# A change to a kernel

A Trainium2 kernel in raw Bass. Each change is traced through the code before it is run; then its result is given, and at the end why.

## The inputs

From the reference program:

~~~python
D_MODEL = 1024
BATCH = 1
SEQ = 256
DEPTH = 2
N_HEADS = 16
N_KV_HEADS = 4
HEAD_DIM = D_MODEL // N_HEADS
GROUP = N_HEADS // N_KV_HEADS
QKV_DIM = (N_HEADS + 2 * N_KV_HEADS) * HEAD_DIM
ROT_DIM = HEAD_DIM // 4
ROPE_THETA = 500000.0
MOBA_BLOCK = 256
MOBA_TOPK = 3
MOBA_QCHUNK = 16
SWA_WINDOW = 128
D_FF = 3584
N_EXPERTS = 8
TOP_K = 2
PLE_DIM = 256
LN_EPS = 1e-5
N_EVEN = (DEPTH + 1) // 2
N_ODD = DEPTH // 2
DN_HEADS = 4
DN_HEAD_DIM = 128
DN_WIDTH = DN_HEADS * DN_HEAD_DIM
DN_CONV = 4
DN_CHUNK = 64
SWA_HEADS = 8
SWA_HEAD_DIM = 64
SWA_WIDTH = SWA_HEADS * SWA_HEAD_DIM
DILATED_CONFIGS = ((128, 1), (512, 4), (2048, 16))
ATTN_BLOCK = 128
ROPE_DIM = SWA_HEAD_DIM // 4
D_MIX = DN_WIDTH + SWA_WIDTH
IN_SPLITS = (3 * DN_WIDTH, DN_WIDTH, DN_HEADS, DN_HEADS, SWA_WIDTH, SWA_WIDTH, SWA_WIDTH)
IN_WIDTH = sum(IN_SPLITS)
D_FF_2 = 2816
FFN_CONV = 3
NORM_EPS = 1e-6
_drawn_inputs = setup_inputs
def setup_inputs(seed=0):
    out = dict(first_inputs(seed))
    for name, value in second_inputs(seed + 1).items():
        if name != "x":
            out[name + "_2"] = value
    return out
def setup_inputs(seed=0):
    import zlib
    import numpy as np
    out = dict(_drawn_inputs(seed))
    spreads = {}
    factors = {'sinks': 5.671, 'post_ffn_norm_2': 3.32}
    for name, (base, spread) in spreads.items():
        noise = np.random.default_rng([zlib.crc32(name.encode()), seed]).standard_normal(out[name].shape)
        drawn = base * np.exp(spread * noise) if base else spread * noise
        out[name] = __import__('jax').numpy.asarray(drawn.astype(out[name].dtype))
    for name, factor in factors.items():
        out[name] = (out[name] * factor).astype(out[name].dtype)
    return out
~~~

## The kernel

This version passes the check below. Parts that the changes do not touch are left out, as marked.

~~~python
from contextlib import ExitStack
import numpy as np
import concourse.bass as bass
from concourse import mybir
F32R = mybir.dt.float32r
F32 = mybir.dt.float32
I32 = mybir.dt.int32
ALU = mybir.AluOpType
ACT = mybir.ActivationFunctionType
AXX = mybir.AxisListType.X
P = 128
S = 256
NT = S // P
DM = 1024
KC = DM // P
# ... lines 16 to 19 left out
NE = 8
UNIT = 2048
WARM_START, WARM_LN, WARM_RMS = 4, 2, 4
RAW = 6
SPLIT = 3
# ... lines 25 to 40 left out
def masks():
# ... lines 42 to 45 left out
    def both(rule):
# ... lines 47 to 60 left out
def constants():
# ... lines 62 to 82 left out
    at, cols, n = {}, [], 0
    for name, a in parts.items():
        a = np.asarray(a, dtype=np.float32)
        at[name] = (n, a.shape[1])
        n += a.shape[1]
        cols.append(a)
    return np.ascontiguousarray(np.concatenate(cols, axis=1)), at
# ... lines 90 to 111 left out
class Event:
# ... lines 113 to 119 left out
    def mark(self, *key):
        self.n += self.step or 1
        if self.ev.marked is not None:
            self.ev.marked[self] = self.ev.marked.get(self, 0) + (self.step or 1)
            self.ev.plan.in_loop.add((self.name, key))
        self.ev.plan.value[self.name, key] = self.n
        return self.sem, self.step
# ... lines 127 to 139 left out
    def first(self):
# ... lines 141 to 153 left out
    def mark(self, *key):
        use = 1
        for before, n in self.ev.plan.opens.get(self.name, ()):
            if before < self.ev.seen:
                use = max(use, n)
        self.ev.plan.value[self.name, key] = use
        if self.ev.marked is not None:
            self.ev.plan.in_loop.add((self.name, key))
        return self.sem, 1
def build_program(nc, A, plan, debug=None):
    cst_np, cst_at = constants()
    NC = cst_np.shape[1]
    with ExitStack() as ctx:
        def sb(name, shape, dt=F32):
            return ctx.enter_context(nc.sbuf_tensor(name, shape, dt))
        raw = sb("raw", [P, RAW, UNIT])
        w_hi = sb("w_hi", [P, SPLIT, UNIT], F32R)
        w_lo = sb("w_lo", [P, SPLIT, UNIT], F32R)
# ... lines 172 to 183 stand in the diff
        pos_i = sb("pos_i", [P, NT], I32)
        flag_i = sb("flag_i", [P, 1], I32)
        ARENA = 10240
        arena = sb("arena", [P, ARENA])
# ... lines 188 to 203 left out
        Rf = R[:, :, :].rearrange("p t d -> p (t d)")
# ... lines 205 to 224 left out
        ffn = carve(0, [("sg", (2, 2, S)), ("cbg", (2, 2, S)), ("cbv", (2, 2, S)), ("gg", (2, 2, S)), ("h", (2, 2, S)),
                        ("sum", (2, 2, S)), ("cor", (2, 2, S))])
# ... lines 227 to 237 left out
        bank = [ctx.enter_context(nc.psum_tensor(f"bank{b}", [P, 512], F32)) for b in range(8)]
# ... lines 239 to 280 left out
        wr_s = [sb(f"wr_{part}", [P, KC, NE], F32R) for part in ("hi", "lo")]
        wba_s = sb("wba_hi_lo", [P, 2, KC, 16], F32R)
# ... lines 283 to 291 left out
            E.groups = Groups(ev, "groups", 1)
# ... lines 293 to 300 left out
        M = events("")
# ... lines 302 to 314 left out
        xs_ready = ev.new("xT_split")
# ... lines 316 to 331 left out
        def turn_before(event, *key):
            sem, v = event.at(*key)
            return sem, v - plan.per.get(event.name, 0)
        wo_halves = [("wo", t, nb, 2 * nb + t, (nb, t)) for nb in range(2) for t in range(NT)]
        y_halves = [("y", t, nb, 2 * t + nb, (t, nb)) for t in range(NT) for nb in range(2)]
        def stream_order():
            for L in range(4):
# ... lines 339 to 346 left out
                else:
                    n = FFN_STEPS[L]
                    gu, dw, pre = ("wu_ffn_gu", "wu_ffn_d", ()) if L == 0 else ("wu_up", "wu_down", (L - 2,))
# ... lines 350 to 360 left out
        def expert_order():
            def gu(f):
# ... lines 363 to 385 left out
        after = expert_base + NE * TURN
# ... lines 387 to 413 left out
        def split_hi(E, ac, i):
            src = wait_loaded(E, ac, i)
# ... lines 416 to 443 left out
        def _(sp):
# ... lines 445 to 467 left out
            def load_first():
                for n, (i, a, b) in enumerate(PIECES):
                    cols = slice(a % 4 * 512, (b - 1) % 4 * 512 + 512)
# ... lines 471 to 477 left out
            for key, arr, idx in stream_order():
# ... lines 479 to 512 left out
                src = A[arr][idx] if len(idx) > 1 else A[arr][idx[0]]
                sp.dma_start(raw[:, i % RAW, :], src).then_inc(*M.loaded[i % RAW].mark())
# ... lines 515 to 521 left out
        def _(gp):
            def load(*loads):
                for dst, src, key in loads:
                    gp.dma_start(dst, src).then_inc(*params.mark())
                for dst, src, key in loads:
                    plan.value[params.name, key] = params.n
            def load_vec(v):
                s = v % VSLOTS
                if v >= VSLOTS:
                    old = v - VSLOTS
                    if old >= 8:
                        gp.wait_ge(*x_ready.at(2, "mix" if old == 8 else "ffn", 1))
                    elif old % 2 == 0:
                        gp.wait_ge(*vec_used.at(old))
                    else:
                        gp.wait_ge(*x_ready.at(old // 4, "mix" if old % 4 == 1 else "ffn", 1))
# ... lines 538 to 548 left out
            gp.wait_ge(*M.loaded[1].first())
# ... lines 550 to 592 left out
            def rope_late(L):
                gp.wait_ge(*angles_done.at("cos"))
                for t in range(NT):
                    gp.wait_ge(*M.free[2 + t].at("qkv", L, 1, t))
# ... lines 597 to 604 left out
                    nc.gpsimd.tensor_tensor(x1, tm[0], tm[1], ALU.subtract).then_inc(*pool_products.mark())
# ... lines 606 to 639 left out
        def _(pe):
# ... lines 641 to 645 left out
            def turn_tile(stage, t, ready, scaled=False, half=None):
                pe.wait_ge(*(half or ready)(t))
                for g in range(2):
# ... lines 649 to 651 left out
                    for c in range(4):
                        dst, src = o[:, c * P:(c + 1) * P], X[:, t, (4 * g + c) * P:(4 * g + c + 1) * P]
# ... lines 654 to 657 left out
                    mm.then_inc(*M.groups.mark("tx", stage, t, g))
            def tile_ready(stage, t, parts=range(2)):
                for g in parts:
                    if stage[0] < 2:
                        pe.wait_ge(*M.free[turn_bank(stage, t, g)].at("xT", stage, t, g))
                    else:
                        pe.wait_ge(*xs_ready.at(stage, t, g))
# ... lines 665 to 676 left out
            def mm3(o, l, r, first, last, lone=True, lcols=slice(None), rcols=slice(None)):
                for n, (i, j) in enumerate(((0, 0), (0, 1), (1, 0))):
                    mm = nc.tensor.matmul(o, l[i], r[j], start=(first and n == 0), stop=(last and n == 2),
                                          skip_group_check=not lone)
                return mm
            def part(name, L, units, n, lhs, b0, i, t, chunks=range(4)):
                key = (units, L, 2 * n + i)
                u = unit(M, pe, key)
                o = open_bank(M, b0 + t) if i == 0 and chunks[0] == 0 else bank[b0 + t]
                for kc in (4 * i + c for c in chunks):
                    mm = mm3(o[:, :], [a[:, kc, t * P:(t + 1) * P] for a in lhs],
                             [w[:, (kc % 4) * 512:(kc % 4 + 1) * 512] for w in u], kc == 0, kc == KC - 1)
                if chunks[-1] < 3:
                    return
                last = (name, L, n, t) if i else ("unit",) + key
                if i or t:
                    mm.then_inc(*M.groups.mark(*last))
                if t:
                    released(M, unit_at[key], *last)
            def first_parts():
                for n, (i, a, b) in enumerate(PIECES):
                    key = ("qkv", 0, 4 + i)
                    pe.wait_ge(*xs_ready.at("first", n))
                    pe.wait_ge(*(M.lo.at("unit", i) if n in LAST_PIECE else first_lo.at(n)))
                    for t in range(NT):
# ... lines 702 to 708 stand in the diff
                            mm.then_inc(*M.groups.mark(*last))
                    if n in LAST_PIECE:
                        released(M, unit_at[key], *last)
            def third_part(t):
                key = ("qkv", 0, 0)
                o = open_bank(M, t)
                if t == 0:
                    pe.wait_ge(*first_lo.at(len(PIECES)))
                for kc in range(4):
# ... lines 718 to 728 stand in the diff
                        for t in range(NT):
                            tile_ready(stage, t, (i,))
                    u = unit(M, pe, key)
                    for half in range(2):
                        for m in range(2):
                            b = 4 + 2 * half + m
                            o = open_bank(M, b) if i == 0 else bank[b]
                            both = o[:, :].rearrange("p (a n) -> p a n", a=2)
                            for kc in range(4 * i, 4 * i + 4):
# ... lines 738 to 744 stand in the diff
                    name = ("gu", L, s, 1) if i else ("unit", "gu", L, s, 0)
# ... lines 746 to 752 stand in the diff
                        for m in range(2):
# ... lines 754 to 760 stand in the diff
                        mm.then_inc(*M.groups.mark(*name_a))
                        released(M, unit_at[key], *name_a)
                    else:
                        released(M, unit_at[key], *names_b[1])
            def scores(L, p, kc, qT=att["qT"], kT=att["kT"]):
# ... lines 766 to 805 left out
            def mixer(L):
# ... lines 807 to 810 left out
                stage = (L, "in")
                if L == 0:
# ... lines 813 to 843 stand in the diff
                    if i < 8:
                        scores(L, i, i // 2)
                    if i == 8:
                        out_ready(L, range(2))
                        part("wo", L, "wo", 0, aT, 0, 0, 0, range(2))
# ... lines 849 to 859 left out
            def out_projection(L, late):
                part("wo", L, "wo", 1, aT, 2, 0, 0)
                if L < 2:
                    part("wo", L, "wo", 1, aT, 2, 0, 1)
                out_ready(L, late)
                part("wo", L, "wo", 0, aT, 0, 1, 0)
                part("wo", L, "wo", 1, aT, 2, 1, 0)
                if L >= 2:
                    part("wo", L, "wo", 1, aT, 2, 0, 1)
                part("wo", L, "wo", 0, aT, 0, 1, 1)
                part("wo", L, "wo", 1, aT, 2, 1, 1)
# ... lines 871 to 886 stand in the diff
                    if i == 4:
                        for t in range(NT):
                            pe.wait_ge(*M.free[t].at("oT", L, t))
                        part("wo", L, "wo", 0, aT, 0, 0, 0, range(1))
# ... lines 891 to 894 left out
                    if i >= 4 and i < 6:
                        part("wo", L, "wo", 0, aT, 0, 0, i - 4, range(1, 4) if i == 4 else range(4))
                out_projection(L, range(4))
            def dense_ffn(L):
                n = FFN_STEPS[L]
                def gate_up(s):
                    if s < n - 2:
# ... lines 902 to 908 stand in the diff
                    pe.wait_ge(*hidden.at(L, s))
                    for t in tiles:
                        for nb in range(2):
                            o = open_bank(M, 2 * t + nb) if s == 0 else bank[2 * t + nb]
                            for m in range(2):
                                c0 = m * DM + nb * 512
                                mm = mm3(o[:, :], [a[:, s % 2, m, t * P:(t + 1) * P] for a in hT],
                                         [w[:, c0:c0 + 512] for w in d], s == 0 and m == 0, s == n - 1 and m == 1)
# ... lines 917 to 932 left out
            def router():
                pe.wait_ge(*wsmall.at("wr"))
                o = open_bank(M, 0)
                for kc in range(KC):
# ... lines 937 to 943 stand in the diff
                for t in range(NT):
                    mm = nc.tensor.transpose(o[:, t * NE:(t + 1) * NE], moe["lgT"][0:NE, t * P:(t + 1) * P], ident[0:NE, 0:NE])
# ... lines 946 to 949 left out
                nc.tensor.matmul(o[:, 0:NE], C("before"), memb[:, 0, :], start=True, stop=True)
                nc.tensor.matmul(o[:, NE:2 * NE], ones, memb[:, 0, :], start=True, stop=False)
                nc.tensor.matmul(o[:, NE:2 * NE], C("before"), memb[:, 1, :], start=False, stop=True)
# ... lines 953 to 965 left out
            def gathered(E, tag, which):
                for g in range(2):
                    pe.wait_ge(*E.free[2 + g].at(tag, which, "xe", g))
# ... lines 969 to 975 left out
            def experts(E, tag, base):
# ... lines 977 to 997 left out
                def down(f):
                    o = [open_bank(E, nb) if f == 0 else bank[nb] for nb in range(2)]
                    for i in range(2):
# ... lines 1001 to 1004 left out
                        for nb in range(2):
                            for c in range(2):
                                cc = 2 * i + c
                                c0 = c * DM + nb * 512
# ... lines 1009 to 1025 left out
            def delta(L):
# ... lines 1027 to 1032 left out
                def turn_feature(c0, t):
                    return lambda dst, h: nc.tensor.transpose(dst, dn["cv"][:, c0 + h, t * P:(t + 1) * P], ident)
                def rows_of(col, t):
                    return lambda dst, h: nc.tensor.transpose(dst, col[:, t, h:h + 1].to_broadcast([P, P]), ident)
                def lengths(name, src, b):
                    o = open_bank(M, b)
                    for t in range(NT):
                        for h in range(DN_H):
                            c = t * DN_H + h
# ... lines 1042 to 1048 stand in the diff
                    open_bank(M, j)
                project(1, 0, (0,))
# ... lines 1051 to 1059 stand in the diff
                pe.wait_ge(*M.free[6].at("ba", L))
                o = open_bank(M, 7)
                for t in range(NT):
# ... lines 1063 to 1078 left out
                for j in range(2):
                    open_bank(M, j)
                project(2, 0)
# ... lines 1082 to 1091 stand in the diff
                                                                lambda h: dn["kb"][:, h, t * P:(t + 1) * P]))
                for t in range(NT):
                    heads(open_bank(M, 6 + t), "kq", t, product(lambda h: dn["cv"][:, DN_H + h, t * P:(t + 1) * P],
                                                                lambda h: dn["cv"][:, h, t * P:(t + 1) * P]))
                def of_level(n, name, t, b, pair):
                    o = open_bank(M, b)
# ... lines 1098 to 1108 stand in the diff
                    for t in range(NT):
                        pe.wait_ge(*inverse.at(L, n, "LT", t))
                        pe.wait_ge(*(M.free[t].at("lv", L, 0, "X", t) if n == 1 else M.free[2 + t].at("lv", L, n - 1, "D", t)))
                        of_level(n, "X", t, t, lambda dst, i: nc.tensor.matmul(dst, dn["LT"][:, i, :], dn["D"][:, i, :], start=True, stop=True))
# ... lines 1113 to 1119 stand in the diff
                            pe.wait_ge(*M.free[4 + t].at("lv", L, n - 1, "DT", t))
                        if n < LEVELS - 1:
                            of_level(n, "D", t, 2 + t, lambda dst, i: nc.tensor.matmul(dst, dn["DT"][:, i, :], dn["Xl"][:, i, :], start=True, stop=True))
                        else:
                            of_level(n, "DT", t, 6 + t, lambda dst, i: nc.tensor.matmul(dst, dn["Xl"][:, i, :], dn["DT"][:, i, :], start=True, stop=True))
                    if n == 2:
# ... lines 1126 to 1132 stand in the diff
                    pe.wait_ge(*M.free[6 + t].at("kn", L, t))
                for t in range(NT):
# ... lines 1135 to 1176 left out
            def embeddings(L, nb):
                u = wait_loaded(M, pe, unit_at["pp", L])
                pe.wait_ge(*params.at("pT", L))
                for t in range(NT):
                    o = open_bank(M, 4 + 2 * nb + t)
                    for kc in range(2):
                        mm = nc.tensor.matmul(o[:, :], pT[:, kc, t * P:(t + 1) * P],
                                              u[:, kc * DM + nb * 512:kc * DM + (nb + 1) * 512],
                                              start=(kc == 0), stop=(kc == 1))
# ... lines 1186 to 1188 left out
            def embedding_gate(L):
                stage = (L, "ffn")
# ... lines 1191 to 1197 stand in the diff
                    idle_products(3, 512, 512)
                turn_tile(stage, 0, ready, half=(lambda t: x_half.at(L, "ffn", t)) if L else None)
# ... lines 1200 to 1203 left out
                tile_ready(stage, 0, (0,))
# ... lines 1205 to 1223 left out
                turn_tile((L, "mix"), 0, lambda t: x_ready.at(L, "mix", t))
                keep_warm(WARM_LN, 6)
                turn_tile((L, "mix"), 1, lambda t: x_ready.at(L, "mix", t), half=lambda t: x_half.at(L, "mix", t))
# ... lines 1227 to 1249 left out
            for L in range(2, 4):
                def enter(which, t):
# ... lines 1252 to 1258 stand in the diff
                if L == 3:
                    idle_products(7, 512, 256)
# ... lines 1261 to 1272 left out
        def _(ac):
# ... lines 1274 to 1277 left out
            def copy_T(stage, L, t):
                for g in range(2):
                    b = turn_bank(stage, t, g)
                    if L < 2:
                        ac.wait_ge(*M.groups.at("tx", stage, t, g))
                        src = bank[b][:, :].rearrange("p (c n) -> p c n", n=P)
# ... lines 1284 to 1290 stand in the diff
                    ac.wait_ge(*M.groups.at(name, L, n, t))
                    nc.scalar.activation(dst[:, t, :], bank[b0 + t][:, :], ACT.Copy, scale=scale) \
                        .then_inc(*M.free[b0 + t].mark(name, L, n, t))
            def copy_heads(L, key, banks, dst):
                for t in range(NT):
                    ac.wait_ge(*M.groups.at("qkT", L, t, key))
                    nc.scalar.copy(dst[:, :, t * P:(t + 1) * P], bank[banks + t][:, :].rearrange("p (c n) -> p c n", n=P)) \
                        .then_inc(*M.free[banks + t].mark("qkT", L, t, key))
            def exps(L, p):
# ... lines 1300 to 1304 left out
                for e in range(2):
                    for q, (a, b, at) in enumerate(TILES):
                        cols = slice(at, at + b - a + (L == 1))
# ... lines 1308 to 1310 left out
            def turned(L, p):
                for e in range(2):
# ... lines 1313 to 1315 left out
                    nc.scalar.copy(att["pt"][:, e, :], bank[6 + e][:, 0:384]).then_inc(*M.free[6 + e].mark("pt", L, 2 * p + e))
            def heads_out(L, p, out0):
                ac.wait_ge(*M.groups.at("pv", L, p))
                nc.scalar.copy(aT[0][:, out0 + p, :], bank[2 + p % 2][:, 0:S]).then_inc(*M.act.mark("aT", L, p))
            def mixer(L):
                def block(n, b0, tiles=range(NT)):
                    block_out("qkv", L, n, b0, att["qn"][:, :, n * 512:(n + 1) * 512], DH ** -0.5 if n < 2 else 1.0, tiles)
# ... lines 1323 to 1371 left out
            def root(L, which, t, src, scale, eps):
                ac.wait_ge(*stats.at(L, which, t))
                nc.scalar.activation(sd[:, t:t + 1], src, ACT.Sqrt, bias=eps, scale=scale).then_inc(*rooted.mark(L, which, t))
# ... lines 1375 to 1401 left out
            def corrections(L, s, half):
                ac.wait_ge(*M.groups.at("gu", L, s, half))
# ... lines 1404 to 1412 left out
            def dense_act(L):
                n = FFN_STEPS[L]
                for s in range(n):
                    b = 4 + 2 * (s % 2)
                    walk("gu", L, s, 0)
                    if L == 0:
# ... lines 1419 to 1426 left out
                        else:
                            ac.wait_ge(*M.groups.at("gu", L, s, 0))
# ... lines 1429 to 1436 left out
                    for half, buf in enumerate((ffn["cbg"], ffn["cbv"])):
# ... lines 1438 to 1440 left out
                        else:
                            ac.wait_ge(*M.groups.at("gu", L, s, half))
                        for m in range(2):
                            c = half * 22 + 2 * s + m
                            src = ffn["sum"][:, half, m, :] if s < n - 2 else bank[b + half][:, m * S:(m + 1) * S]
# ... lines 1446 to 1458 left out
            def gathered(E, tag, which):
                for g in range(2):
                    ac.wait_ge(*E.groups.at(tag, which, "ga", g))
                    nc.scalar.copy(xe[0][:, 4 * g:4 * g + 4, :], bank[2 + g][:, :].rearrange("p (c n) -> p c n", n=P)) \
                        .then_inc(*E.act.mark(tag, which, "xe", g))
            def experts(E, tag, base):
# ... lines 1465 to 1470 left out
                def silu(f):
                    b = 4 + 2 * (f % 2)
                    walk("gu", f, 0, 0)
                    ac.wait_ge(*E.groups.at(tag, "gu", f, 0))
# ... lines 1475 to 1483 left out
                def turned(f):
# ... lines 1485 to 1487 left out
                    nc.scalar.copy(hTe[0][:, f % 2, :], bank[2 + f % 2][:, :]).then_inc(*E.act.mark(tag, "hTe", f))
# ... lines 1489 to 1503 left out
                for h in range(2):
                    nc.scalar.copy(moe["ye"][:, h * 512:(h + 1) * 512], bank[h][:, :]).then_inc(*E.free[h].mark(tag, "ye", h))
                walk("dn", EXP_STEPS - 1, 1)
            def delta(L):
# ... lines 1508 to 1517 left out
                def square(name, dst, j0):
                    ac.wait_ge(*M.act.at("silu", L, j0 + 1))
                    nc.scalar.activation(dst, dn["cv"][:, 2 * j0:2 * j0 + 4, :], ACT.Square).then_inc(*squares.mark(L, name))
# ... lines 1521 to 1527 left out
                nc.scalar.copy(dn["baT"], bank[6][0:16, 0:S]).then_inc(*M.free[6].mark("ba", L))
# ... lines 1529 to 1590 left out
                nc.scalar.copy(dn["u"][:, 0:DN_H, :].rearrange("p a b -> p (a b)"), bank[0][:, :]).then_inc(*M.free[0].mark("u", L, 0))
                ac.wait_ge(*M.groups.at("u", L, 1))
                nc.scalar.copy(dn["u"][:, DN_H:, :].rearrange("p a b -> p (a b)"), bank[1][:, :]).then_inc(*M.free[1].mark("u", L, 1))
                ac.wait_ge(*M.groups.at("wT", L))
                nc.scalar.copy(dn["wT"].rearrange("p a b -> p (a b)"), bank[4][:, :]).then_inc(*M.free[4].mark("wT", L))
                ac.wait_ge(*M.groups.at("state", L))
                nc.scalar.copy(dn["state"].rearrange("p a b -> p (a b)"), bank[5][:, :]).then_inc(*M.free[5].mark("state", L))
# ... lines 1598 to 1606 left out
            for n, (i, a, b) in enumerate(PIECES[:2]):
                cols = slice(a * 512, b * 512)
                ac.dma_start(raw[:, i, cols], A["wu_qkv"][0, 4 + i][:, cols]).then_inc(*first_w[n].mark())
# ... lines 1610 to 1616 stand in the diff
                    ac.wait_ge(*first_w[n].at())
                nc.scalar.copy(w_hi[:, i, cols], raw[:, i, cols]) \
                    .then_inc(*(M.hi.mark("unit", i) if n in LAST_PIECE else first_hi.mark(n)))
            half = UNIT // 2
            ac.wait_ge(*first_w[-1].at())
            nc.scalar.copy(w_hi[:, 2, 0:half], raw[:, 2, 0:half]).then_inc(*first_hi.mark(len(PIECES)))
            wait_loaded(M, ac, 2)
            nc.scalar.copy(w_hi[:, 2, half:UNIT], raw[:, 2, half:UNIT]).then_inc(*M.hi.mark("unit", 2))
# ... lines 1625 to 1631 left out
            for L in range(2):
# ... lines 1633 to 1637 left out
                if L == 1:
                    ac.wait_ge(*params.at("wr"))
                    nc.scalar.copy(wr_s[0][:, :, :], wr[:, :, :]).then_inc(*M.act.mark("wr"))
# ... lines 1641 to 1657 left out
                else:
# ... lines 1659 to 1661 left out
                    nc.scalar.copy(moe["lgT"][0:NE, :], bank[0][0:NE, 0:S]).then_inc(*M.free[0].mark("router"))
                    for t in range(NT):
                        ac.wait_ge(*x_ready.at(L, "mix", t))
# ... lines 1665 to 1677 left out
                    with ac.If(r > 0):
# ... lines 1679 to 1684 left out
                        for i in range(SPLIT):
                            nc.scalar.copy(w_hi[:, place(after + i), :], raw[:, (after + i) % RAW, :]) \
                                .then_inc(*V.hi.mark("again", i))
# ... lines 1688 to 1692 left out
                def sigmoid(nb, t):
                    ac.wait_ge(*M.groups.at("pg", L, nb, t))
                    nc.scalar.activation(att["sg"][:, 2 * nb + t, :], bank[2 * nb + t][:, :], ACT.Sigmoid) \
                        .then_inc(*M.free[2 * nb + t].mark("pg", L, nb, t))
# ... lines 1697 to 1709 left out
            for L in range(2, 4):
                if L == 2:
# ... lines 1712 to 1716 left out
                    nc.scalar.copy(wba_s[:, :, :, 0:8], wba[:, :, :, :]).then_inc(*M.act.mark("wba"))
# ... lines 1718 to 1746 left out
        def _(ve):
# ... lines 1748 to 1757 left out
            def rest_T(stage, L, t, parts=range(2)):
                for g in parts:
                    b = turn_bank(stage, t, g)
# ... lines 1761 to 1768 stand in the diff
                    else:
                        V_.tensor_tensor(dst, turned_in[:, 2 * t + g, :, :], hi, ALU.subtract) \
                            .then_inc(*xs_ready.mark(stage, t, g))
# ... lines 1772 to 1775 left out
            def rope(L, blocks, h0, h1, cos, sin, tiles=range(NT)):
                n_h = h1 - h0
                for t in tiles:
# ... lines 1779 to 1790 left out
                    last = V_.tensor_tensor(x2, tm[2], tm[3], ALU.add)
# ... lines 1792 to 1892 left out
            def post_products(L, which, v, t, halves):
                w = vec_row(v)
                for name, th, nb, b, key in halves:
# ... lines 1896 to 1900 left out
                    cols = slice(nb * 512, (nb + 1) * 512)
                    step(V_.tensor_tensor(R[:, t, cols], bank[b][:, :], w[:, cols], ALU.mult))
            def post_residual(L, which, t, halves):
                ve.wait_ge(*rooted.at(L, which, t))
                chain(V_.reciprocal(rstd[:, t:t + 1], sd[:, t:t + 1]))
                if (L, which) == (3, "ffn"):
                    for nb in range(2):
                        cols = slice(nb * 512, (nb + 1) * 512)
# ... lines 1909 to 1919 left out
            def pre_scale(L, which, rt, t):
                ve.wait_ge(*rooted.at(L, rt, t))
                ve.wait_ge(*x_ready.at(*((L, "mix", t) if which == "mix" else (1, "ple", t) if L == 2 else (2, "ffn", t))))
# ... lines 1923 to 1933 left out
            def sum_half(L, s, half):
                ve.wait_ge(*M.groups.at("gu", L, s, half))
# ... lines 1936 to 1940 left out
            def dense_dve(L):
                n = FFN_STEPS[L]
                for s in range(n):
                    b = 4 + 2 * (s % 2)
                    walk("gu", L, s, 0)
                    if L == 0:
# ... lines 1947 to 1954 left out
                        else:
                            ve.wait_ge(*M.free[b].at("sg", L, s))
                            ve.wait_ge(*M.groups.at("gu", L, s, 1))
# ... lines 1958 to 2099 left out
            def delta(L):
# ... lines 2101 to 2141 left out
                for t in range(NT):
                    ve.wait_ge(*M.groups.at("grow", L, t))
                    gr = bank[4 + t][:, :].rearrange("p (h n) -> p h n", n=P)
                    if t == 0:
                        V_.tensor_tensor(kdsc, ngc[:, 0, :], gr[:, :, P - 1], ALU.subtract).then_inc(*decay.mark(L, "last"))
# ... lines 2147 to 2171 left out
                def decayed(name, b0, dst, t):
                    ve.wait_ge(*M.groups.at(name, L, t))
                    V_.tensor_tensor(dst[:, t * DN_H:(t + 1) * DN_H, :], bank[b0 + t][:, :].rearrange("p (h n) -> p h n", n=P),
                                     dn["gam"][:, t * DN_H:(t + 1) * DN_H, :], ALU.mult).then_inc(*M.free[b0 + t].mark(name, L, t))
                    ve.wait_ge(*M.free[b0 + t].at(name, L, t))
                def rope_local(h0, blocks):
                    rope(L, blocks, h0, h0 + 8, C("cos2").rearrange("p (a b) -> p a b", b=8), C("sin2").rearrange("p (a b) -> p a b", b=8))
                def token_keys():
                    for t in range(NT):
                        ve.wait_ge(*M.groups.at("kn", L, t))
                        for h in range(DN_H):
                            dst, sc = (dn["kdec"], kdsc) if t == 0 else (dn["kbg"], bexp)
# ... lines 2184 to 2218 left out
                for n in range(1, LEVELS):
# ... lines 2220 to 2222 left out
                    for t in range(NT):
                        dst = dn[which][:, half[t], :]
# ... lines 2225 to 2255 left out
                V_.tensor_tensor(dn["vn"].rearrange("p a b -> p (a b)"), dn["u"][:, DN_H:, :].rearrange("p a b -> p (a b)"),
                                 bank[1][:, :], ALU.subtract).then_inc(*M.free[1].mark("ws", L))
# ... lines 2258 to 2276 left out
            M.ev.seen = V.ev.seen = 0
            V_.memset(arena[:, 0:512], 0.0).then_inc(*zeros_ready.mark())
# ... lines 2279 to 2286 stand in the diff
            half = UNIT // 2
            ve.wait_ge(*first_hi.at(len(PIECES)))
            V_.tensor_tensor(w_lo[:, 2, 0:half], raw[:, 2, 0:half], w_hi[:, 2, 0:half].bitcast(F32), ALU.subtract) \
                .then_inc(*first_lo.mark(len(PIECES)))
            ve.wait_ge(*M.hi.at("unit", 2))
            V_.tensor_tensor(w_lo[:, 2, half:UNIT], raw[:, 2, half:UNIT], w_hi[:, 2, half:UNIT].bitcast(F32), ALU.subtract) \
# ... lines 2293 to 2318 left out
            for L in range(2):
# ... lines 2320 to 2335 left out
                if L == 1:
                    ve.wait_ge(*M.act.at("wr"))
                    V_.tensor_tensor(wr_s[1][:, :, :], wr[:, :, :], wr_s[0][:, :, :].bitcast(F32), ALU.subtract).then_inc(*wsmall.mark("wr"))
                walk("wo", L, 0)
                walk("wo", L, 2)
                norm_tile(L, "mix", 4 * L, 0, take_wo)
                norm_tile(L, "mix", 4 * L, 1, take_wo, True)
# ... lines 2343 to 2350 left out
                        norm_tile(L, "ffn", 4 * L + 2, t, take_y)
# ... lines 2352 to 2355 left out
                else:
# ... lines 2357 to 2370 left out
                    with ve.If(r > 0):
# ... lines 2372 to 2376 left out
                        for i in range(SPLIT):
                            u = after + i
                            ve.wait_ge(*V.hi.at("again", i))
                            V_.tensor_tensor(w_lo[:, place(u), :], raw[:, u % RAW, :], w_hi[:, place(u), :].bitcast(F32), ALU.subtract) \
                                .then_inc(*V.lo.mark("again", i))
                    def take_rows(t, nb, total):
                        ve.wait_ge(*high_in[t].at(t))
                        ve.wait_ge(*low_added.at(t))
                        cols = slice(nb * 512, (nb + 1) * 512)
                        chain(V_.scalar_tensor_tensor(R[:, t, cols], moe["y"][:, 1, t, cols], whi[:, t:t + 1], R[:, t, cols],
                                                      ALU.mult, ALU.add, accum_out=total))
                    norm_tile(L, "ffn", 4 * L + 2, 0, take_rows, True)
# ... lines 2389 to 2391 left out
                    tile_normed(L, "ffn", 4 * L + 2, 1)
                    rest_T((L, "ffn"), L, 1)
                def gated_by(nb, t):
                    ve.wait_ge(*M.free[2 * nb + t].at("pg", L, nb, t))
# ... lines 2396 to 2436 left out
                post_tile(L, "mix", 4 + 2 * L, 0, wo_halves)
                walk("wo", L, 2)
                pre_scale(L, "mix", "pre", 0)
                post_tile(L, "mix", 4 + 2 * L, 1, wo_halves)
# ... lines 2441 to 2445 left out
                post_tile(L, "ffn", 5 + 2 * L, 0, y_halves)
# ... lines 2447 to 2461 left out
def layout(a):
# ... lines 2463 to 2470 left out
    def paired(g, u):
        lead, n = g.shape[:-2], g.shape[-1] // 256
        k = len(lead)
        both = np.stack([w.reshape(lead + (2, 4, P, n, 256)) for w in (g, u)], axis=-2)
        both = both.transpose(tuple(range(k)) + (k + 3, k, k + 2, k + 1, k + 4, k + 5))
# ... lines 2476 to 2496 left out
    for L in range(2):
        rowsv += [np32("ln_mix_g")[L], np32("ln_mix_b")[L], np32("ln_ffn_g")[L], np32("ln_ffn_b")[L]]
    for L in range(2):
# ... lines 2500 to 2507 left out
    for name, src in (("wu_eg", "w_exp_gate"), ("wu_eu", "w_exp_up")):
# ... lines 2509 to 2544 left out
~~~

## The check

Each version is built for the chip and then run in the instruction-level simulator with its race detector on. The run must end, and the outputs must be finite and agree with the reference within bounds. A version can fail by a data race, a semaphore race, a deadlock, NaN or inf, wrong values, a read of memory that it has not written, or a refusal by the build. The simulator fills memory that was never written with NaN and refuses most reads of bytes that still belong to an earlier tile.

## Change 1, to the kernel above

~~~diff
--- before.py
+++ after.py
@@ -172,12 +172,19 @@
         cst = sb("cst", [P, NC])
         X = sb("X", [P, NT, DM])
         R = sb("R", [P, NT, DM])
-        x_both = sb("xT", [P, 2, KC, S], F32R)
-        xT = [x_both[:, part, :, :] for part in range(2)]
+        x_room = sb("xT", [P, 2 * KC * S + 128], F32R)
+        TOKENS_AT = {(0, "mix"): 64, (0, "ffn"): 448, (1, "in"): 448, ("expert",): 480, (1, "ffn"): 320, (2, "in"): 320,
+                     (2, "mix"): 256, (3, "in"): 416, (3, "mix"): 480}
+        def both_parts(stage):
+            at = TOKENS_AT.get(stage, 0) // 4
+            return x_room[:, at:at + 2 * KC * S].rearrange("p (part c n) -> p part c n", part=2, c=KC)
+        def turned_of(*stage):
+            both = both_parts(stage)
+            return [both[:, part, :, :] for part in range(2)]
         aT = [sb(f"aT_{part}", [P, KC, S], F32R) for part in ("hi", "lo")]
         hT = [a[:, 0:4, :].rearrange("p (i m) n -> p i m n", m=2) for a in aT]
         hTe = [a[:, 4:8, :].rearrange("p (i m) n -> p i (m n)", m=2) for a in aT]
-        xe = [a[:, 0:4, :].rearrange("p c n -> p (c n)").rearrange("p (c n) -> p c n", n=P) for a in xT]
+        xe = [a[:, 0:4, :].rearrange("p c n -> p (c n)").rearrange("p (c n) -> p c n", n=P) for a in turned_of("expert")]
         msk = sb("msk", [P, 1024])
         vec = sb("vec", [P, VSLOTS, DM])
         small = sb("small", [P, 704])
@@ -702,7 +709,7 @@
                         o = open_bank(M, 4 + t) if n == 0 else bank[4 + t]
                         for kc in range(a, b):
                             cols = slice((kc % 4) * 512, (kc % 4 + 1) * 512)
-                            mm = mm3(o[:, :], [x[:, kc, t * P:(t + 1) * P] for x in xT], [w_hi[:, i, cols], w_lo[:, i, cols]],
+                            mm = mm3(o[:, :], [x[:, kc, t * P:(t + 1) * P] for x in turned_of(0, "in")], [w_hi[:, i, cols], w_lo[:, i, cols]],
                                      kc == 0, kc == KC - 1)
                         last = ("qkv", 0, 2, t) if i else ("unit",) + key
                         if n in LAST_PIECE and (i or t):
@@ -718,11 +725,12 @@
                     if kc == 2:
                         unit(M, pe, key)
                     cols = slice(kc * 512, (kc + 1) * 512)
-                    mm = mm3(o[:, :], [x[:, kc, t * P:(t + 1) * P] for x in xT], [w_hi[:, 2, cols], w_lo[:, 2, cols]], kc == 0, False)
+                    mm = mm3(o[:, :], [x[:, kc, t * P:(t + 1) * P] for x in turned_of(0, "in")], [w_hi[:, 2, cols], w_lo[:, 2, cols]], kc == 0, False)
                 if t:
                     mm.then_inc(*M.groups.mark("unit", *key))
                     released(M, unit_at[key], "unit", *key)
             def features(L, s, stage=None):
+                x_both, x_hi = both_parts((L, "mix")), turned_of(L, "mix")[0]
                 for i in range(2):
                     key = ("gu", L, s, i)
                     if stage:
@@ -738,7 +746,7 @@
                                 c0 = (kc % 4) * 512 + half * 256 + m * P
                                 nc.tensor.matmul(both, u[0][:, c0:c0 + P], x_both[:, :, kc, :], start=(kc == 0), stop=False,
                                                  skip_group_check=True)
-                                mm = nc.tensor.matmul(o[:, S:2 * S], u[1][:, c0:c0 + P], xT[0][:, kc, :], start=False,
+                                mm = nc.tensor.matmul(o[:, S:2 * S], u[1][:, c0:c0 + P], x_hi[:, kc, :], start=False,
                                                       stop=(kc == KC - 1), skip_group_check=True)
                         if i == 1:
                             mm.then_inc(*M.groups.mark("gu", L, s, half))
@@ -746,7 +754,7 @@
                     if i == 0:
                         mm.then_inc(*M.groups.mark(*name))
                     released(M, unit_at[key], *name)
-            def features_in(o, key_a, key_b, cols, name_a, names_b, units=range(2)):
+            def features_in(x, o, key_a, key_b, cols, name_a, names_b, units=range(2)):
                 for i, key in ((i, (key_a, key_b)[i]) for i in units):
                     u = unit(M, pe, key)
                     for half in range(2):
@@ -754,7 +762,7 @@
                             for kc in range(4 * i, 4 * i + 4):
                                 c0 = (kc % 4) * 512 + cols(half, m)
                                 mm = mm3(o[half][:, m * S:(m + 1) * S], [w[:, c0:c0 + P] for w in u],
-                                         [a[:, kc, :] for a in xT], kc == 0 and m == 0, kc == KC - 1, lone=False)
+                                         [a[:, kc, :] for a in x], kc == 0 and m == 0, kc == KC - 1, lone=False)
                         if i == 1:
                             mm.then_inc(*M.groups.mark(*names_b[half]))
                     if i == 0:
@@ -813,31 +821,31 @@
                     first_parts()
                 else:
                     tile_ready(stage, 0, (0,))
-                    part("qkv", L, "qkv", 2, xT, 4, 0, 0)
+                    part("qkv", L, "qkv", 2, turned_of(L, "in"), 4, 0, 0)
                     turn_tile(stage, 1, lambda t: x_ready.at(L - 1, "ple", t))
                     tile_ready(stage, 0, (1,))
-                    part("qkv", L, "qkv", 2, xT, 4, 1, 0)
+                    part("qkv", L, "qkv", 2, turned_of(L, "in"), 4, 1, 0)
                     for i in range(2):
                         tile_ready(stage, 1, (i,))
-                        part("qkv", L, "qkv", 2, xT, 4, i, 1)
+                        part("qkv", L, "qkv", 2, turned_of(L, "in"), 4, i, 1)
                 for i in range(2):
                     for t in range(NT):
                         if L == 0 and i == 0:
                             third_part(t)
                         else:
-                            part("qkv", L, "qkv", 0, xT, 0, i, t)
+                            part("qkv", L, "qkv", 0, turned_of(L, "in"), 0, i, t)
                 if L == 0:
                     pe.wait_ge(*consts.at())
                 turn_heads(L, "k", keys, lambda t: roped.at(L, t, NHEAD), 6)
-                part("qkv", L, "qkv", 1, xT, 2, 0, 0)
-                part("qkv", L, "qkv", 1, xT, 2, 0, 1)
+                part("qkv", L, "qkv", 1, turned_of(L, "in"), 2, 0, 0)
+                part("qkv", L, "qkv", 1, turned_of(L, "in"), 2, 0, 1)
                 turn_heads(L, 0, queries(0), lambda t: roped.at(L, t, 0), 6)
-                part("qkv", L, "qkv", 1, xT, 2, 1, 0)
+                part("qkv", L, "qkv", 1, turned_of(L, "in"), 2, 1, 0)
                 turned_heads(L, "k", 6)
                 turned_heads(L, 0, 6)
                 scores(L, 0, 0)
                 scores(L, 1, 0)
-                part("qkv", L, "qkv", 1, xT, 2, 1, 1)
+                part("qkv", L, "qkv", 1, turned_of(L, "in"), 2, 1, 1)
                 for i in range(2, 11):
                     if i == 4:
                         turned_heads(L, 1, 2)
@@ -871,16 +879,16 @@
             def local_attention(L):
                 def both(t, c):
                     return qk2[:, t, c * P:(c + 1) * P]
-                part("in", L, "in", 6, xT, 2, 0, 1)
+                part("in", L, "in", 6, turned_of(L, "in"), 2, 0, 1)
                 turn_heads(L, 0, both, lambda t: roped.at(L, t, 0), 4)
                 turn_heads(L, "k", lambda t, c: both(t, 4 + c), lambda t: roped.at(L, t, 8), 6)
                 turn_outputs(L)
-                part("in", L, "in", 6, xT, 2, 1, 0)
+                part("in", L, "in", 6, turned_of(L, "in"), 2, 1, 0)
                 turned_heads(L, 0, 4)
                 turned_heads(L, "k", 6)
                 scores(L, 0, 0, local_qT, local_kT)
                 scores(L, 1, 1, local_qT, local_kT)
-                part("in", L, "in", 6, xT, 2, 1, 1)
+                part("in", L, "in", 6, turned_of(L, "in"), 2, 1, 1)
                 for i in range(2, 7):
                     if i < 4:
                         scores(L, i, i, local_qT, local_kT)
@@ -902,7 +910,7 @@
                         features(L, s, None if s else (L, "mix"))
                     else:
                         o = [open_bank(M, 4 + 2 * (s % 2) + half) for half in range(2)]
-                        features_in(o, ("gu", L, s, 0), ("gu", L, s, 1), lambda half, m: half * 256 + m * P,
+                        features_in(turned_of(L, "mix"), o, ("gu", L, s, 0), ("gu", L, s, 1), lambda half, m: half * 256 + m * P,
                                     ("unit", "gu", L, s, 0), [("gu", L, s, 0), ("gu", L, s, 1)])
                 def down(s, tiles=range(NT)):
                     d = unit(M, pe, ("dn", L, s))
@@ -937,7 +945,7 @@
                     if kc % 4 == 0:
                         for t in range(NT):
                             tile_ready((1, "mix"), t, (kc // 4,))
-                    mm = mm3(o[0:NE, 0:S], [w[:, kc, :] for w in wr_s], [a[:, kc, :] for a in xT], kc == 0, kc == KC - 1)
+                    mm = mm3(o[0:NE, 0:S], [w[:, kc, :] for w in wr_s], [a[:, kc, :] for a in turned_of(1, "mix")], kc == 0, kc == KC - 1)
                 mm.then_inc(*M.groups.mark("router"))
                 pe.wait_ge(*M.free[0].at("router"))
                 o = open_bank(M, 1)
@@ -1042,7 +1050,7 @@
                             mm = nc.tensor.matmul(o[:, c:c + 1], src[:, h, t * P:(t + 1) * P], ones[:, 0:1], start=True, stop=True)
                     mm.then_inc(*M.groups.mark(name, L))
                 def project(nb, b0, units=range(2)):
-                    features_in([bank[b0 + j] for j in range(2)], ("in", L, 2 * nb), ("in", L, 2 * nb + 1),
+                    features_in(turned_of(L, "in"), [bank[b0 + j] for j in range(2)], ("in", L, 2 * nb), ("in", L, 2 * nb + 1),
                              lambda j, m: (2 * j + m) * P, ("unit", "in", L, 2 * nb),
                              [("cv", L, 2 * nb), ("cv", L, 2 * nb + 1)], units)
                 for j in range(2):
@@ -1051,9 +1059,9 @@
                 pe.wait_ge(*wsmall.at("wba"))
                 o = open_bank(M, 6)
                 for kc in range(KC):
-                    nc.tensor.matmul(o[0:16, 0:S], wba_s[:, L - 2, kc, :], xT[0][:, kc, :], start=(kc == 0), stop=False,
+                    nc.tensor.matmul(o[0:16, 0:S], wba_s[:, L - 2, kc, :], turned_of(L, "in")[0][:, kc, :], start=(kc == 0), stop=False,
                                      skip_group_check=True)
-                    mm = nc.tensor.matmul(o[0:8, 0:S], wba_s[:, L - 2, kc, 0:8], xT[1][:, kc, :], start=False, stop=(kc == KC - 1),
+                    mm = nc.tensor.matmul(o[0:8, 0:S], wba_s[:, L - 2, kc, 0:8], turned_of(L, "in")[1][:, kc, :], start=False, stop=(kc == KC - 1),
                                           skip_group_check=True)
                 mm.then_inc(*M.groups.mark("ba", L))
                 project(1, 0, (1,))
@@ -1082,10 +1090,10 @@
                 pe.wait_ge(*decay.at(L, "brk"))
                 for t in range(NT):
                     heads(open_bank(M, 2 + t), "brow", t, rows_of(brk, t))
-                part("in", L, "in", 4, xT, 4, 0, 0)
+                part("in", L, "in", 4, turned_of(L, "in"), 4, 0, 0)
                 pe.wait_ge(*squares.at(L, "q"))
                 lengths("ssq", dn["sqq"], 7)
-                part("in", L, "in", 4, xT, 4, 0, 1)
+                part("in", L, "in", 4, turned_of(L, "in"), 4, 0, 1)
                 for t in range(NT):
                     pe.wait_ge(*M.free[2 + t].at("brow", L, t))
                     heads(open_bank(M, 2 + t), "kk", t, product(lambda h: dn["cv"][:, DN_H + h, t * P:(t + 1) * P],
@@ -1098,11 +1106,11 @@
                     for h in range(DN_H):
                         mm = pair(o[:, h * P:(h + 1) * P], t * DN_H + h)
                     mm.then_inc(*M.groups.mark("lv", L, n, name, t))
-                part("in", L, "in", 4, xT, 4, 1, 0)
+                part("in", L, "in", 4, turned_of(L, "in"), 4, 1, 0)
                 for t in range(NT):
                     pe.wait_ge(*inverse.at(L, 0, "LT", t))
                     of_level(0, "X", t, t, lambda dst, i: nc.tensor.transpose(dst, dn["LT"][:, i, :], ident))
-                part("in", L, "in", 4, xT, 4, 1, 1)
+                part("in", L, "in", 4, turned_of(L, "in"), 4, 1, 1)
                 for t in range(NT):
                     heads(open_bank(M, 6 + t), "kn", t, turn_feature(DN_H, t))
                 for n in range(1, LEVELS):
@@ -1113,7 +1121,7 @@
                         if n > 1:
                             of_level(n - 1, "DT", t, 4 + t, lambda dst, i: nc.tensor.transpose(dst, dn["D"][:, i, :], ident))
                     for i, t in {3: ((0, 0), (0, 1)), 4: ((1, 0),), 5: ((1, 1),)}.get(n, ()):
-                        part("in", L, "in", 5, xT, 6, i, t)
+                        part("in", L, "in", 5, turned_of(L, "in"), 6, i, t)
                     for t in range(NT):
                         pe.wait_ge(*M.free[t].at("lv", L, n, "X", t))
                         if n > 1:
@@ -1126,7 +1134,7 @@
                         pe.wait_ge(*M.act.at("silu", L, 5))
                         for t in range(NT):
                             heads(open_bank(M, 6 + t), "vn", t, turn_feature(2 * DN_H, t))
-                part("in", L, "in", 6, xT, 2, 0, 0)
+                part("in", L, "in", 6, turned_of(L, "in"), 2, 0, 0)
                 for t in range(NT):
                     pe.wait_ge(*M.free[6 + t].at("lv", L, LEVELS - 1, "DT", t))
                 for t in range(NT):
@@ -1191,7 +1199,7 @@
                 def ready(t):
                     return x_ready.at(L, "ffn", t)
                 def gate(nb, i, t):
-                    part("pg", L, "pg", nb, xT, 2 * nb, i, t)
+                    part("pg", L, "pg", nb, turned_of(L, "ffn"), 2 * nb, i, t)
                 embeddings(L, 0)
                 if L:
                     embeddings(L, 1)
@@ -1252,7 +1260,7 @@
                     turn_tile((L, which), t, lambda t: prenorm.at(L, which, t), True)
                 def gate_part(i, t):
                     tile_ready((L, "in"), t, (i,))
-                    part("in", L, "in", 3, xT, 4, i, t)
+                    part("in", L, "in", 3, turned_of(L, "in"), 4, i, t)
                 enter("in", 0)
                 idle_products(7, 512, 512)
                 gate_part(0, 0)
@@ -1284,7 +1292,7 @@
                     else:
                         ac.wait_ge(*M.free[b].at("xT", stage, t, g))
                         src = turned_in[:, 2 * t + g, :, :]
-                    nc.scalar.copy(xT[0][:, 4 * g:4 * g + 4, t * P:(t + 1) * P], src) \
+                    nc.scalar.copy(turned_of(*stage)[0][:, 4 * g:4 * g + 4, t * P:(t + 1) * P], src) \
                         .then_inc(*M.act.mark("xT", stage, t, g))
             def block_out(name, L, n, b0, dst, scale=1.0, tiles=range(NT)):
                 for t in tiles:
@@ -1610,7 +1618,7 @@
             for n, (i, a, b) in enumerate(PIECES):
                 cols = slice(a % 4 * 512, (b - 1) % 4 * 512 + 512)
                 ac.wait_ge(*first_x[n].at())
-                nc.scalar.copy(xT[0][:, a:b, :], Rf.rearrange("p (c n) -> p c n", n=S)[:, a:b, :]).then_inc(*M.act.mark("xT", "first", n))
+                nc.scalar.copy(turned_of(0, "in")[0][:, a:b, :], Rf.rearrange("p (c n) -> p c n", n=S)[:, a:b, :]).then_inc(*M.act.mark("xT", "first", n))
                 if n in LAST_PIECE:
                     wait_loaded(M, ac, i)
                 else:
@@ -1761,8 +1769,8 @@
                     ve.wait_ge(*M.groups.at("tx", stage, t, g))
                     ve.wait_ge(*M.act.at("xT", stage, t, g))
                     cols = slice(t * P, (t + 1) * P)
-                    hi = xT[0][:, 4 * g:4 * g + 4, cols].bitcast(F32)
-                    dst = xT[1][:, 4 * g:4 * g + 4, cols]
+                    hi = turned_of(*stage)[0][:, 4 * g:4 * g + 4, cols].bitcast(F32)
+                    dst = turned_of(*stage)[1][:, 4 * g:4 * g + 4, cols]
                     if L < 2:
                         V_.tensor_tensor(dst, bank[b][:, :].rearrange("p (c n) -> p c n", n=P), hi, ALU.subtract) \
                             .then_inc(*M.free[b].mark("xT", stage, t, g))
@@ -2279,8 +2287,8 @@
             for n, (i, a, b) in enumerate(PIECES):
                 cols = slice(a % 4 * 512, (b - 1) % 4 * 512 + 512)
                 ve.wait_ge(*M.act.at("xT", "first", n))
-                V_.tensor_tensor(xT[1][:, a:b, :], Rf.rearrange("p (c n) -> p c n", n=S)[:, a:b, :],
-                                 xT[0][:, a:b, :].bitcast(F32), ALU.subtract).then_inc(*xs_ready.mark("first", n))
+                V_.tensor_tensor(turned_of(0, "in")[1][:, a:b, :], Rf.rearrange("p (c n) -> p c n", n=S)[:, a:b, :],
+                                 turned_of(0, "in")[0][:, a:b, :].bitcast(F32), ALU.subtract).then_inc(*xs_ready.mark("first", n))
                 ve.wait_ge(*(M.hi.at("unit", i) if n in LAST_PIECE else first_hi.at(n)))
                 V_.tensor_tensor(w_lo[:, i, cols], raw[:, i, cols], w_hi[:, i, cols].bitcast(F32), ALU.subtract) \
                     .then_inc(*(M.lo.mark("unit", i) if n in LAST_PIECE else first_lo.mark(n)))
~~~

### Trace

1. The hunks in the diff's order.
 - Allocation: `xT` `[P, 2, KC, S]` becomes `x_room` `[P, 4224]` F32R. `both_parts(stage)` gives a view at `TOKENS_AT.get(stage, 0) // 4`, and `turned_of` splits it into hi and lo. `xe` uses the `("expert",)` view.
 - `first_parts`, `third_part`: operands from stage (0, "in").
 - `features`: local `x_both` and `x_hi` from (L, "mix").
 - `features_in`: a new first argument `x`; callers in `dense_ffn` and `project` pass it.
 - `mixer`, `local_attention`, `delta`, `gate_part`: views of (L, "in").
 - `router`: view of (1, "mix"). `gate`: view of (L, "ffn").
 - ScalarE `copy_T` and the first pieces, VectorE `rest_T` and the first pieces: views by stage.
 - No semaphore, PSUM bank or wait changes.

2. Bounds. The longest offset is 480 // 4 = 120. The view is 2 * 8 * 256 = 4096 elements, so its end is 4216, below 4224. The others are 64→16, 448→112, 320→80, 256→64, 416→104. All count elements of 4 bytes, so every start is a multiple of the element size, which is the rule in the Trainium skill's SBUF page. The rearrangement with part=2, c=8 leaves n=256. Each later dim steps inside one partition's row. Bounds and shapes close.

3. Is the operand of `features` still legal? `x_both[:, :, kc, :]` is [128, 2, 256] with steps 2048 and 1, as in the old tensor; output is 512 fp32, one bank. `xe` flattens `a[:, 0:4, :]`, 1024 contiguous elements at 120 and 2168, into eight chunks of 128. Legal.

4. Names. `turned_of("expert")` makes the tuple ("expert",), the dictionary key. `turned_of(*stage)` with (1, "in") rebuilds that tuple. `both` inside `features` is a local PSUM view and does not hide `both_parts`. Printed users of `xT[...]` as a Python name are all replaced; the strings "xT" in the `mark` and `at` calls are semaphore keys. Lines 977 to 997 of the experts are left out, so whether they use these names cannot be seen.

5. Do writer and reader agree on the offset of each stage?
 - (0, "in"): ScalarE and VectorE pieces at 0; `first_parts`, `third_part` and L = 0 `part` calls at 0.
 - (0, "mix"): `copy_T`/`rest_T` at 16; `features(0, ...)` and `features_in(turned_of(L, "mix"), ...)` at 16.
 - (0, "ffn"): 112, read by `gate`. (1, "in"): 112, read by `mixer(1)`.
 - (1, "mix"): absent from the table, 0 on both sides; read by `router`.
 - Expert: `xe` alone, 120 on both sides.
 - (1, "ffn") and (2, "in"): 80. (2, "mix"): 64. (3, "in"): 104. (3, "mix"): 120.
 The stage passed to `copy_T` is also the key of `M.groups.at("tx", stage, t, g)`, marked by `turn_tile` with the same stage, and `tile_ready` waits with that stage. The offset therefore follows the key. No unwritten read arises.

6. The real question: a shifted view makes a new stage's tile overlap other chunks and the other part of the old stage. Example (0, "in")→(0, "mix"): ScalarE writes t=0, g=0, hi, chunk 0 at [16, 144). Under offset 0 that touches chunk 0 of tile 0 at [0, 128) and tile 1 at [128, 256). Is tile 1's last read complete?
 The write waits on `M.groups.at("tx", stage, t, g)`. TensorE's matmuls start and complete in program order, by the Trainium skill's TensorE page, and the increment sits on the transpose itself. So the write is safe if every old-stage read stands before the new stage's first `turn_tile`. All `part("qkv", 0, ...)` calls stand in `mixer`, and `turn_tile((L, "mix"), 0, ...)` comes later in the layer. Closed.

7. (0, "mix")→(0, "ffn"), 16→112. The ffn tile is normed from y banks holding the last `down`, which waits `hidden.at(L, s)` for the last s; that needs all `features` and `features_in` products. `turn_tile(stage, 0, ready, ...)` follows on TensorE. Closed.

8. (0, "ffn")→(1, "in") is the dangerous handover. `enter`-like turns of tile 0 may precede the gate's products on tile 1, since `x_ready.at(L - 1, "ple", t)` is per tile. Different offsets would put tile 0's write on tile 1's columns. Both are 448 bytes, so tile 0 and tile 1 columns remain disjoint as before. For (1, "ffn")→(2, "in") the turns (`enter`) follow all of the gate's products on TensorE, and both entries are 320 as well. Closed by the equal table entries.

9. (1, "in")→(1, "mix"), 112→0. The last read is `part("qkv", L, "qkv", 1, turned_of(L, "in"), 2, 1, 1)`, before the attention loop from i = 2 and before `out_projection`. Turns of (1, "mix") depend on the wo output. Closed.

10. (1, "mix")→expert, 0→120. `xe` hi covers [120, 1144) and so now reaches chunk 4 of the old hi, [1024, 1280), which it did not before. The router reads all eight kc before `mm.then_inc(*M.groups.mark("router"))`. The gathers' token selection comes from that result, and ScalarE waits `E.groups.at(tag, which, "ga", g)`, marked by TensorE later in order. Closed. Later expert passes use the same view at the same offset, so their reuse is unchanged.

11. Expert→(1, "ffn"), 120→80. The ffn norm takes the experts' rows of y, and its transposes follow the expert products on TensorE. ScalarE waits the tx increment. Closed.

12. (2, "in")→(2, "mix"), 80→64. Last "in" read is `part("in", L, "in", 6, turned_of(L, "in"), 2, 1, 1)` in `local_attention`, ahead of `out_projection`. For L >= 2 ScalarE waits `M.free[b].at("xT", ...)`, behind a VectorE evacuation of the transposed bank, so it too follows the transposes. (2, "mix")→(3, "in"), 64→104: the turn needs x of (2, "ffn"), hence the final `down`, hence all features. (3, "in")→(3, "mix") repeats the first.

13. Write against write across engines: new hi at offset 120 ends at 2168 and overlays old lo from 2048, a VectorE write. That write was signalled by `M.free[b]` or `xs_ready`, which TensorE waited in `tile_ready` before reading, and TensorE's tx increment comes later. In the other direction, VectorE's new lo at 2048 over old hi up to 2160 waits tx as well as `M.act.at("xT", ...)`. Both chains close.

14. Space: growth is 128 * 4 = 512 bytes per partition. `VSLOTS`, `NC` and other allocations are left out, so the total cannot be formed.

15. Nothing printed fails. The riskiest new access is a next-layer tile 0 write beside gate reads of tile 1, closed by the equal offsets 448/448; the other shifts are closed by the tx wait and TensorE's order. The remaining doubt is the unseen space total. The forecast is that it passes.

Verdict before the run: it passes the check (chance of passing: 88 in 100).

### Result

The version passed the check.

## Why change 1 passed

A near version failed with a data race:

~~~text
RaceCondition: Single-core race (core 0)
WRITE(xT) without proper synchronization with prior op READ(xT) which is PE instruction #1813, but this WRITE is only synchronized with PE instructions through #1811.
Prior Instruction I-3202 :  PE Matmult out=[dt.float32@bank3_set:[[512, 128], [1, 512]]] in=[dt.float32r@w_lo_set+2048:[[6144, 128], [1, 512]], dt.float32r@xT_set+1168:[[4224, 128], [1, 128]]] start_tensor_calc=False stop_tensor_calc=False tile_size=(128, 128) tile_position=(0, 0) 
Current Instruction I-10759 : ACT TensorCopy wait:S[groups]>=139 out=[dt.float32r@xT_set+1136:[[4224, 128], [256, 4], [1, 128]]] in=[dt.float32@bank1_set:[[512, 128], [1, 512]]]  update:S[act_step]++1
~~~

From that version to this one:

~~~diff
--- before.py
+++ after.py
@@ -174,5 +174,5 @@
         R = sb("R", [P, NT, DM])
         x_room = sb("xT", [P, 2 * KC * S + 128], F32R)
-        TOKENS_AT = {(0, "mix"): 64, (0, "ffn"): 64, (1, "in"): 448, ("expert",): 480, (1, "ffn"): 256, (2, "in"): 320,
+        TOKENS_AT = {(0, "mix"): 64, (0, "ffn"): 448, (1, "in"): 448, ("expert",): 480, (1, "ffn"): 320, (2, "in"): 320,
                      (2, "mix"): 256, (3, "in"): 416, (3, "mix"): 480}
         def both_parts(stage):
~~~

The riskiest handover is a gate stage to the next layer's `"in"` stage. Tile 0 of (1, "in") is transposed while TensorE still has gate products of tile 1 to run, so the `tx` wait does not cover those reads. Only disjoint columns protect them, and that needs equal offsets: (0, "ffn") and (1, "in") both 448 // 4 = 112.

The near version had (0, "ffn") at 64 // 4 = 16. Its message shows this. The read `xT_set+1168` is 16 + 4 * 256 + 128: chunk 4, tile 1, into `bank3_set`, hence `gate` with nb = 1, t = 1. The write `xT_set+1136` is 112 + 4 * 256: ScalarE's copy of chunks 4 to 7, tile 0, stage (1, "in"). Its chunk-4 run covers 1136 to 1263, the read 1168 to 1295. The wait `S[groups]>=139` orders PE only through #1811, and the read is #1813. With 448, the read starts at 1264, just past the write.

The near version's (1, "ffn") stood at 64 against 80; no message shows a race there. The rule, that a write must be ordered after prior reads of the same bytes, comes from the message; the offsets come from the code.

On a chip. No chip run of this version is shown, and a pass in the simulator leaves that open.

The trace in hindsight. Step 8 decided it: it named the per-tile turn beside tile 1's gate reads and the equal entries, and the near version's message shows exactly that overlap. One example in step 13 is false: no full hi at offset 120 overlays an old lo that starts at 2048. The expert view at 120 follows (1, "mix") at 0, but its hi ends at 1144. The full hi that ends at 2168 is (3, "mix"), and the lo of (3, "in") before it starts at 104 + 2048 = 2152. The wait chain that the step gives does not depend on the number. The other numbers recount: end 4216 below 4224, growth 512 bytes, `xe` hi to 1144, old hi at 112 ending at 2160. Step 12's VectorE evacuation for L >= 2 is a guess, since the lines that mark it are left out. Steps 7, 10 and 11 also lean on unprinted norm and expert lines. The pass settles the space doubt of step 14, and for this simulated run the unseen users of step 4.

To carry over. When successive stages share one buffer at shifted offsets, find each handover where a new tile is written before the old stage's reads of another tile are done, and check that the two offsets there keep the tiles' columns disjoint.
